# A change to a kernel

A Trainium2 kernel in raw Bass. Each change is traced through the code before it is run; then its result is given, and at the end why.

## The inputs

From the reference program:

~~~python
D_MODEL = 1024
BATCH = 1
SEQ = 256
DEPTH = 2
CHUNK = 64
HEAD_DIM = 64
SWA_HEADS = 8
SWA_KV_HEADS = 2
SWA_GROUP = SWA_HEADS // SWA_KV_HEADS
SWA_WINDOW = 128
SWA_WIN_CHUNKS = (SWA_WINDOW + CHUNK - 1) // CHUNK
RWKV_HEADS = 4
RWKV_W_RANK = 64
RWKV_A_RANK = 64
RWKV_G_RANK = 128
RWKV_GN_EPS = 64e-5
FOX_HEADS = 4
FOX_BLOCK = 128
DSA_HEADS = 4
IDX_HEADS = 4
IDX_DIM = 64
DSA_TOPK_MAX = 256
DSA_BLOCK = 128
D_FF = 2816
N_EXPERTS = 8
TOP_K = 2
D_FF_EXPERT = 1408
N_DENSE = (DEPTH + 1) // 2
N_MOE = DEPTH // 2
N_BRANCHES = 4
DN_ALPHA = (2 * DEPTH) ** 0.25
DN_BETA = (8 * DEPTH) ** -0.25
LN_EPS = 1e-5
ATTN_SCALE = HEAD_DIM ** -0.5
IDX_SCALE = IDX_DIM ** -0.5
IDX_W_SCALE = IDX_HEADS ** -0.5
SWA_Q = SWA_HEADS * HEAD_DIM
SWA_KV = SWA_KV_HEADS * HEAD_DIM
RWKV_W = RWKV_HEADS * HEAD_DIM
FOX_W = FOX_HEADS * HEAD_DIM
DSA_W = DSA_HEADS * HEAD_DIM
MIX_WIDTHS = (SWA_Q, RWKV_W, FOX_W, DSA_W)
MIX_WIDTH = SWA_Q + RWKV_W + FOX_W + DSA_W
D_IN = sum(IN_GROUPS)
def setup_inputs(seed=0):
    out = dict(first_inputs(seed))
    for name, value in second_inputs(seed + 1).items():
        if name != "x":
            out[name + "_2"] = value
    return out
def setup_inputs(seed=0):
    import zlib
    import numpy as np
    out = dict(_drawn_inputs(seed))
    spreads = {}
    factors = {'swa_sinks': 8.0,
     'rwkv_w_up': 8.0,
     'rwkv_a0': 7.995,
     'rwkv_k_k': 8.0,
     'rwkv_k_a': 3.975,
     'rwkv_gn_g': 4.98,
     'rwkv_gn_b': 7.933,
     'gate_bias': 3.769,
     'router_b': 4.769,
     'b_mod_2': 2.89,
     'norm_mix_2': 8.0,
     'moba_q_norm_2': 8.0,
     'moba_k_norm_2': 8.0,
     'moba_out_norm_2': 8.0,
     'diff_q_norm_2': 8.0,
     'diff_k_norm_2': 8.0,
     'diff_lambda_2': 4.545,
     'diff_subln_2': 8.0,
     'norm_ffn_2': 7.114}
    for name, (base, spread) in spreads.items():
        noise = np.random.default_rng([zlib.crc32(name.encode()), seed]).standard_normal(out[name].shape)
        drawn = base * np.exp(spread * noise) if base else spread * noise
        out[name] = __import__('jax').numpy.asarray(drawn.astype(out[name].dtype))
    for name, factor in factors.items():
        out[name] = (out[name] * factor).astype(out[name].dtype)
    return out
~~~

## The kernel

This version passes the check below. Parts that the changes do not touch are left out, as marked.

~~~python
from contextlib import ExitStack, contextmanager
import math
import numpy as np
import concourse.bass as bass
from concourse import mybir
F32 = mybir.dt.float32
U32 = mybir.dt.uint32
I32 = mybir.dt.int32
ALU = mybir.AluOpType
ACT = mybir.ActivationFunctionType
AX = mybir.AxisListType.X
P = 128
D = 1024
KT = D // P
SEQ = 256
NT = SEQ // P
# ... lines 17 to 20 left out
FF = 1408
UNIT_FF = 256
FT = FF // P
STEPS = (FT + 1) // 2
FFN_STEPS = 2 * FF // UNIT_FF
# ... lines 26 to 32 left out
BEFORE_MOE = DEPTH * (13 + 16 + 4) + 3 * FFN_STEPS
# ... lines 34 to 56 left out
FIRST_BANK, PAIR_BANK, SIDE_BANK, LAST_BANK = 2, 3, 0, 1
MOD_HOME = {("ffn1", 0): 0, ("ffn2", 0): 1}
# ... lines 59 to 66 left out
N_PAR = sum(n for _, n in PARAMS)
# ... lines 68 to 87 left out
    def ready(self, kind, *key, back=0):
        value, looped = self.known.value[(kind, key)] if self.known else (1, False)
        if looped:
            step = self.known.per_turn[kind]
            return self.sem(kind), self.turn * step + (value + self.credit(kind) - back * step)
        return self.sem(kind), value
    @contextmanager
    def turns(self, eng, n, inner=None):
        before = dict(self.count)
# ... lines 97 to 108 left out
def build(nc, a, out, known):
    with ExitStack() as ctx:
        S = Signals(nc, ctx, known)
        made, ready = S.made, S.ready
# ... lines 113 to 116 left out
        xT = sb("xT", [P, KT, SEQ])
        oT = sb("oT", [P, 10, SEQ])
        rows = sb("rows", [P, 2, D])
        par = sb("par", [P, DEPTH, sum(n for _, n in PARAMS)])
# ... lines 121 to 127 left out
        ident = sb("ident", [P, P])
# ... lines 129 to 145 left out
        psum = ctx.enter_context(nc.psum_tensor("psum", [P, 8, 512], F32))
        top = [0]
        def view(*shape, parts=P, at=None):
            n = int(np.prod(shape))
            o = top[0] if at is None else at
            if at is None:
                top[0] += n
            assert o + n <= ARENA, (o, n)
            v = arena[0:parts, o:o + n]
            names = "abcde"[:len(shape)]
            if len(shape) > 1:
                v = v.rearrange("p (%s) -> p %s" % (" ".join(names), " ".join(names)),
                                **{k: s for k, s in zip(names, shape)})
            return v
# ... lines 160 to 188 left out
        score, picked, part = view(NT, SEQ), view(2, SEQ), view(SEQ)
# ... lines 190 to 192 left out
        assert top[0] <= gate_at - 5 * D, top[0]
        wb_first = view(5, D, at=gate_at - 5 * D)
        top[0] = 0
        wb_last = view(5, D)
        prod = view(2, 2, 512)
        mergedT = view(KT, SEQ, at=10 * D)
# ... lines 199 to 205 stand in the diff
        xgT, yb = view(KT, WIDE), view(2, 3, 512)
        number, before = view(WIDE), view(P)
        onehot, ranked, assigned = view(NT, 2, N_EXP), view(NT, 2, N_EXP), view(NT, N_EXP)
        rank, over, code = [view(NT, 2) for _ in range(3)]
        most, rounds, rounds_i = view(2), view(2), view(2).bitcast(I32)
        xsil, other = view(3, 256), view(WIDE)
# ... lines 212 to 219 left out
        x_slots = ([ring[:, (i + BEFORE_MOE) % SLOTS, :] for i in range(SLOTS)] + [oT[:, 0:8, :].rearrange("p a b -> p (a b)"),
                                                            xT[:].rearrange("p a b -> p (a b)")] + x_slots)
# ... lines 222 to 312 left out
        def dense_units(name, w1, w3, w2):
            for s in range(FFN_STEPS):
                yield (name, "w1", s), [(0, UNIT_FF, kview(w1)[:, :, s * UNIT_FF:(s + 1) * UNIT_FF])]
                yield (name, "w3", s), [(0, UNIT_FF, kview(w3)[:, :, s * UNIT_FF:(s + 1) * UNIT_FF])]
                yield (name, "w2", s), [(None, D, kview(w2)[:, 2 * s:2 * s + 2, :])]
        def expert_units():
            ks = [a[n][0].rearrange("e (k p) c -> p e k c", p=P) for n in ("exp_w1", "exp_w3")]
            fs = a["exp_w2"][0].rearrange("e (f p) d -> p e f d", p=P)
            for q in range(SETS):
                es_ = slice(SET * q, SET * q + SET)
                for c in range(BLOCKS - 1):
                    for w, src in zip(("w1", "w3"), ks):
# ... lines 325 to 329 left out
                for d in range(2):
                    for j in range(FT):
                        yield ("w2", q, d, j), [(1, 0, 512, fs[:, es_, j, 512 * d:512 * d + 512])]
# ... lines 333 to 337 left out
        def x_landed(u, turn):
            mine = range(u % X_SLOTS, len(x_units), X_SLOTS)
            return turn * (16 * sum(x_dmas(v) for v in mine)) + 16 * sum(x_dmas(v) for v in mine if v <= u)
# ... lines 341 to 432 left out
        def _(pool):
            barrier = barrier_of(pool)
            def step(ins, *key):
                ins.then_inc(*made("pool", *key))
                pool.wait_ge(S.sem("pool"), S.count["pool"])
# ... lines 438 to 440 left out
            step(pool.memset(ident[:], 0.0))
            pool.affine_select(out=ident[:], in_=ident[:], compare_op=ALU.not_equal, fill=1.0, base=0,
                               pattern=[[-1, P]], channel_multiplier=1).then_inc(*made("pool", "ident"))
# ... lines 444 to 470 left out
            for kind in (0, 2):
                for t in range(NT):
                    for half in range(2):
                        c = 2 * t + half
                        lo = max(0, c - 2) * CH if kind == 0 else 0
                        k0 = KEYS[t][0]
                        step(pool.memset(mask[HD * half:HD * half + HD, kind, k0 + lo:k0 + (c + 1) * CH], 0.0))
# ... lines 478 to 488 left out
            def spread_rows(l):
                pool.wait_ge(*ready("dve", "mod_ready", l))
                for i in range(2):
                    col = 16 + 24 * i
                    step(pool.tensor_tensor(g_diag[:, i], ident[:].unsqueeze(1).broadcast_to([P, KT, P]),
# ... lines 494 to 541 left out
        def _(act):
            barrier = barrier_of(act)
            def step(ins, *key):
                ins.then_inc(*made("act", *key))
            def two(v):
                return v.rearrange("p (a b) -> p a b", a=2)
# ... lines 548 to 553 left out
            def keep_mod_rows(l):
                act.wait_ge(*ready("pe_job", "mod_rows", l))
                step(act.copy(mod_rows[0:97, 0:4, :].rearrange("p c f -> p (c f)"),
                              psum[0:97, 0:2, :].rearrange("p b f -> p (b f)")), "mod_kept", l)
                step(act.copy(mod_rows[0:97, 4:6, :].rearrange("p c f -> p (c f)"), psum[0:97, 3, :]), "mod_kept", l)
                act.wait_ge(*ready("act", "mod_kept", l))
                for g in range(4):
                    act.dma_start(mod_turned[12 * g:12 * g + 12, :], mod_rows[32 * g:32 * g + 1]
                                  .rearrange("o c (s f) -> o (c s) f", f=P)).then_inc(*made("mod_turned", l, by=16))
            def transposed(tag, t):
                act.wait_ge(*ready("pe_job", "xt", *tag, t))
                for j in range(2):
# ... lines 566 to 587 stand in the diff
                def xstep(ins, *key):
                    ins.then_inc(*made("x_act", *key))
                def keep_tokens(q):
                    for k in range(0, KT, 2):
                        act.wait_ge(*ready("x_pe", "gather", q, k))
                        xstep(act.copy(xgT[:, k, :], psum[:, 6, 0:WIDE]), "xg", q, k)
                def gate_block(q, c):
# ... lines 595 to 600 left out
                    xstep(act.activation(xsil[:, :, 0:n], psum[:, 3 * (c % 2):3 * (c % 2) + 3, 0:n], ACT.Silu),
                          "silu", q, c)
                def keep_block(q, c):
                    n = min(2, FT - 2 * c)
                    act.wait_ge(*ready("x_pe", "turned", q, c))
                    xstep(act.copy(hT[:, 2 * c:2 * c + n, :], psum[:, 6:6 + n, 0:WIDE]), "hT", q, c)
                def keep_scatter(q):
                    act.wait_ge(*ready("x_pe", "scatterT", q))
                    xstep(act.copy(scatterT[:, 0:2, :], psum[:, 6, :].rearrange("p (a b) -> p a b", a=2)),
                          "scatterT", q)
                    xstep(act.copy(scatterT[:, 2, :], psum[:, 7, 0:SEQ]), "scatterT", q)
                def keep_rows_of(q, d):
                    act.wait_ge(*ready("x_pe", "y", q, d))
                    xstep(act.copy(yb[:, d], psum[:, 3 * d:3 * d + 3, :]), "y", q, d)
# ... lines 615 to 634 left out
            def feed_forward(seg, l):
                dense((seg, l))
                if (seg, l) in MOD_HOME:
                    keep_mod_rows(MOD_HOME[(seg, l)])
            def fill(l, n, banks):
                for _ in range(n):
                    j = filled[0] % FILLS
                    filled[0] += 1
                    bank = psum[:, banks[j % len(banks)], :]
                    act.wait_ge(*ready("pe_job", "fill", l, j))
                    if j >= len(FILL_IN):
                        cp, b = gate_place(j - len(FILL_IN))
                        for i in range(2):
                            c = 2 * cp + i
                            step(act.activation(zb[:, b, c, :], bank[:, i * 256:i * 256 + 256],
                                                ACT.Identity, bias=prm(l, "gate_b", b * KT + c)), "filled", l, j)
                    elif FILL_IN[j] == 2:
                        for g in range(2):
                            for h in range(2):
                                step(act.copy(swa_k[hb(h), g, :], bank[hb(g), 0:256]))
                        step(act.copy(swa_v[:], two(bank[:, 256:512])), "filled", l, j)
                    elif FILL_IN[j] == 11:
                        for h in range(2):
                            step(act.copy(dsa_k[hb(h), :], bank[0:HD, 0:256]))
                            step(act.copy(dsa_ki[hb(h), :], bank[HD:P, 0:256]))
                        token = bank[:, 256:400].rearrange("p (t c) -> p t c", t=NT)
                        step(act.copy(dsa_v[:], token[:, :, 0:HD]))
                        step(act.activation(dsa_wi[:], token[:, :, HD:HD + 4], ACT.Copy, scale=SCALE * 0.5))
                        step(act.copy(forget, token[:, :, HD + 4:HD + 8]), "filled", l, j)
                    else:
                        dst = {0: swa_q[:, 0:2, :], 1: swa_q[:, 2:4, :], 7: fox_q, 8: fox_k, 9: fox_v,
                               10: dsa_q, 12: dsa_qi}[FILL_IN[j]]
                        step(act.copy(dst[:], two(bank)), "filled", l, j)
# ... lines 668 to 684 left out
            def attention(l):
                n = len(UNITS1)
                for i in range(n + 2):
# ... lines 688 to 691 left out
                    if i >= 2:
                        turned(l, i - 2)
            def turned(l, i):
# ... lines 695 to 697 left out
                step(act.copy(PT[:, i % 2], psum[:, 4:6, 0:PACK]), "pt", l, UNITS1[i])
# ... lines 699 to 730 left out
            for l in range(DEPTH):
# ... lines 732 to 736 left out
                for i, dst in ((3, raw[:, 0:2, 1:]), (5, raw[:, 4:6, 1:])):
                    act.wait_ge(*ready("pe_job", "in", l, i))
                    step(act.copy(dst, two(psum[:, RAW_BANK[i], :])), "in", l, i)
                fill(l, 1, (6,))
                if l == 0:
                    act.wait_ge(*ready("pe_job", "par"))
                    step(act.copy(par[:], psum[:, PAR_BANK, 0:DEPTH * P].rearrange("p (l c) -> p l c", l=DEPTH)
                                  [:, :, 0:N_PAR]), "par")
                    step(act.activation(cond[:], cond[:], ACT.Silu), "cond")
# ... lines 746 to 758 left out
                step(act.copy(gv[:], psum[:, 2, :].rearrange("p (a b) -> p a b", a=2)), "g", l)
# ... lines 760 to 768 left out
                for i, t in enumerate((tokV, tokB, tokK)):
                    for g in range(2):
# ... lines 771 to 773 left out
                        for odd in range(2):
                            step(act.copy(t[hb(odd), 4 * g:4 * g + 4, :],
# ... lines 776 to 778 left out
                for lv in range(1, 6):
                    for g in range(2):
                        act.wait_ge(*ready("pe_job", "U", l, lv, g))
                        step(act.copy(U[:, 4 * g:4 * g + 4, :].rearrange("p m c -> p (m c)"),
                                      psum[:, 4 * g, 0:256]), "U", l, lv, g)
                    fill(l, G[4][lv - 1], (6, 7))
                for c in range(NC):
# ... lines 786 to 790 left out
                    step(act.copy(SA[:, c % 2].rearrange("p h v -> p (h v)"), psum[:, 1, 0:P]), "SA", l, c)
                    act.wait_ge(*ready("pe_job", "Y", l, c))
                    step(act.copy(yv[:, :, c * CH:(c + 1) * CH],
# ... lines 794 to 814 left out
                if l == 0:
                    act.wait_ge(*ready("dve", "angles"))
                    for side, sign in ((0, -1.0), (1, 1.0)):
                        step(act.activation(trig_sin[:, :, side, :], two(ang[:, 1, :]), ACT.Sin, scale=sign))
                    step(act.activation(trig_cos[:], two(ang[:, 2, :]), ACT.Sin), "trig")
# ... lines 820 to 848 left out
            def modulate(which, l, t):
# ... lines 850 to 852 left out
                for k in range(4, KT):
                    step(act.activation(xT[:, k, t * P:t * P + P], psum[:, 2 * t + 1, (k - 4) * P:(k - 4) * P + P],
                                        ACT.Identity, scale=modcol[:, l, 8 + 24 * i + k:9 + 24 * i + k],
                                        bias=modcol[:, l, 24 * i + k:24 * i + k + 1]), "modulated", which, l, t)
            def keep_rows(l):
                for i in range(2):
                    act.wait_ge(*ready("pe_job", "spread", l, i))
                    step(act.copy(grow[:, i, :], psum[:, 4 + 2 * i:6 + 2 * i, :].rearrange("p b f -> p (b f)")),
# ... lines 861 to 882 left out
            def keep_values(l, n):
# ... lines 884 to 886 left out
                step(act.copy(vtm[:, :, v0:v0 + 256], psum[:, n % 2, :].rearrange("p (t b) -> p t b", t=2)),
# ... lines 888 to 897 left out
            def keep_probs(l, p):
# ... lines 899 to 902 left out
                step(act.copy(PT2[:, p % 2, 0:nh, :], psum[:, 6:6 + nh, 0:PACK]), "pt2", l, p)
# ... lines 904 to 1014 left out
        def _(pe):
            barrier = barrier_of(pe)
            take = slot_of()
            def job(ins, *key):
                ins.then_inc(*made("pe_job", *key))
# ... lines 1020 to 1025 left out
            def turn(src, tag, t, made_by=None):
                if made_by is not None:
                    pe.wait_ge(*ready("dve", *made_by, t))
                for k in range(KT):
                    ins = pe.transpose(psum[:, 2 * t + k // 4, (k % 4) * P:(k % 4) * P + P],
                                       src[:, t, k * P:k * P + P], ident[:])
# ... lines 1032 to 1051 left out
            def turn_mod(l, bank):
                pe.wait_ge(*ready("mod_turned", l))
                ins = pe.transpose(psum[:, bank, 0:48], mod_turned[0:48, :], ident[0:48, 0:48])
# ... lines 1055 to 1066 left out
            def fill(l, n, banks):
                for _ in range(n):
                    j = filled[0] % FILLS
                    filled[0] += 1
                    bank = banks[j % len(banks)]
                    if bank in fill_in:
                        pe.wait_ge(*ready("act", "filled", l, fill_in[bank]))
                    key = ("in", l, FILL_IN[j]) if j < len(FILL_IN) else ("gate", l, *gate_place(j - len(FILL_IN)))
                    w = unit(*key)
                    if key == ("in", l, 9):
                        for t in range(NT):
                            ins = token_tile(psum[:, bank, t * 256:t * 256 + 256], w, 0, 256, t)
                    elif key in (("in", l, 2), ("in", l, 11)):
                        n_tok = P if key[2] == 2 else HD + 8
                        channel_tile(psum[:, bank, 0:256], w, 0, P)
                        for t in range(NT):
                            ins = token_tile(psum[:, bank, 256 + t * n_tok:256 + (t + 1) * n_tok], w, P, n_tok, t)
                    else:
                        for i in range(2):
                            ins = channel_tile(psum[:, bank, i * 256:i * 256 + 256], w, i * P, P)
                    job(ins, "fill", l, j)
                    used(*key)
                    fill_in[bank] = j
            filled, fill_in = [0], {}
            def channel_tile(dst, w, c0, m, act_t=xT):
                for k in range(KT):
                    ins = pe.matmul(dst, w[:, k * 256 + c0:k * 256 + c0 + m], act_t[:, k, :],
                                    start=(k == 0), stop=(k == KT - 1))
                return ins
            def token_tile(dst, w, c0, n, t, act_t=xT):
                for k in range(KT):
# ... lines 1098 to 1105 stand in the diff
                                            gT[:, s % 2, f * 256 + t * P:f * 256 + t * P + P],
                                            w2[:, f * D + h * 512:f * D + h * 512 + 512],
                                            start=(s == 0 and f == 0), stop=(s == FFN_STEPS - 1 and f == 1))
                return ins
# ... lines 1110 to 1180 stand in the diff
                pe.wait_ge(*ready("dve", "assigned"))
                pe.matmul(psum[:, 5, 0:8], before[:], assigned[:, 0, :], start=True, stop=True)
                pe.matmul(psum[:, 5, 8:16], ones[:], assigned[:, 0, :], start=True, stop=False)
                pe.matmul(psum[:, 5, 8:16], before[:], assigned[:, 1, :], start=False, stop=True)
                pe.matmul(psum[:, 5, 16:24], ones[:], assigned[:, 0, :], start=True, stop=False)
                job(pe.matmul(psum[:, 5, 16:24], ones[:], assigned[:, 1, :], start=False, stop=True), "ranks")
# ... lines 1187 to 1218 left out
                def block(q, c, w):
                    for kp in range(KT // 2):
                        if w == "w1" and kp == 0 and c >= 2:
                            pe.wait_ge(*ready("x_dve", "g", q, c - 2))
                        ins = spread_unit((w, q, c, kp), 2 * kp, (3 * (c % 2), 256 * (w == "w3")), 256)
                        xjob(ins, "unit", w, q, c, kp)
                    S.also("x_pe", "h1" if w == "w1" else "h3", q, c)
# ... lines 1226 to 1236 left out
                def turn_block(q, c):
                    n = min(2, FT - 2 * c)
                    pe.wait_ge(*ready("x_dve", "g", q, c))
                    for f in range(n):
                        free_bank(6 + f, "x_act", "hT", q, c, after="x_dve")
                        for r in range(3):
                            ins = pe.transpose(psum[:, 6 + f, r * P:r * P + P], hx[:, c % 2, r, f * P:f * P + P],
                                               ident[:])
                    xjob(ins, "turned", q, c)
                def turn_scatter(q):
                    pe.wait_ge(*ready("x_dve", "scatter", q))
                    for r in range(3):
                        if r != 1:
                            free_bank(6 + r // 2, "x_act", "scatterT", q)
                        for t in range(NT):
                            o = (r % 2) * 256 + t * P
                            ins = pe.transpose(psum[:, 6 + r // 2, o:o + P], scatter[:, t, r * P:r * P + P], ident[:])
                    xjob(ins, "scatterT", q)
                def down_unit(q, d, j):
# ... lines 1256 to 1261 left out
                    slot = xunit("w2", q, d, j)
# ... lines 1263 to 1267 left out
                    xjob(ins, "unit", "w2", q, d, j)
# ... lines 1269 to 1278 left out
                with S.turns(pe, n_rounds):
# ... lines 1280 to 1283 left out
                    for q in range(SETS):
                        block(q, 0, "w1")
# ... lines 1286 to 1288 left out
                        block(q, 0, "w3")
                        block(q, 1, "w1")
                        turn_block(q, 0)
                        block(q, 1, "w3")
                        block(q, 2, "w1")
                        turn_block(q, 1)
                        block(q, 2, "w3")
                        block(q, 3, "w1")
                        turn_block(q, 2)
                        block(q, 3, "w3")
                        turn_scatter(q)
                        block(q, 4, "w1")
                        turn_block(q, 3)
                        block(q, 4, "w3")
# ... lines 1303 to 1335 left out
            def scores(l, i, u):
# ... lines 1337 to 1340 left out
                for h in range(2):
                    hd = 2 * hp + h
                    four = slice(HD * h, HD * h + 4)
                    head = ident[four, HD * h + hd:HD * h + hd + 1]
# ... lines 1345 to 1367 left out
            def turn_probs(l, i, u):
# ... lines 1369 to 1371 left out
                for h in range(2):
                    for o in range(0, PACK, P):
                        ins = pe.transpose(psum[:, 4 + h, o:o + P], Sm[:, i % 4, h, o:o + P], ident[:])
# ... lines 1375 to 1400 left out
            def project(l, n):
# ... lines 1402 to 1406 left out
                for t in range(NT):
                    ins = token_tile(psum[:, n % 2, t * 256:t * 256 + 256], w, 0, 256, t)
                job(ins, "in2", l, i)
                used("in2", l, i)
            def turn_heads(l, n):
# ... lines 1412 to 1416 left out
                for ct in range(2):
                    for t in range(NT):
                        ins = pe.transpose(psum[:, 2, ct * 256 + t * P:ct * 256 + t * P + P],
                                           tq[:, b, t * 256 + ct * P:t * 256 + ct * P + P], ident[:])
                job(ins, "qt", l, i)
                turned_last[:] = [("qt", l, i)]
            def turn_outs(l, p):
                pe.wait_ge(*ready("dve", "om", l, p))
                pe.wait_ge(*ready("act", *turned_last[0]))
                for t in range(NT):
                    ins = pe.transpose(psum[:, 2, t * P:t * P + P], om[:, p, t, :], ident[:])
# ... lines 1428 to 1442 left out
            def turn_probs2(l, p):
# ... lines 1444 to 1446 left out
                for h in range(2 if p < 4 else 1):
                    for o in range(0, PACK, P):
                        ins = pe.transpose(psum[:, 6 + h, o:o + P], Sm2[:, p % 4, h, o:o + P], ident[:])
# ... lines 1450 to 1485 left out
            for l in range(DEPTH):
                if l == 0:
                    pe.wait_ge(*ready("pool", "ident"))
# ... lines 1489 to 1514 left out
                if l == 0:
                    pe.wait_ge(S.sem("param"), N_PARAM_LOADS * 16)
                    for i in range(DEPTH):
                        ins = pe.transpose(psum[:, PAR_BANK, i * P:i * P + N_PAR], par_rows[0:N_PAR, i, :],
                                           ident[0:N_PAR, 0:N_PAR])
# ... lines 1520 to 1545 left out
                def token_copy(i, g):
# ... lines 1547 to 1551 left out
                    for cc in range(2):
                        for ct in range(2):
                            c = 2 * g + cc
                            ins = pe.transpose(psum[0:CH, (3, 7)[g], cc * 256 + ct * P:cc * 256 + ct * P + P],
                                               src[:, ct, c * CH:(c + 1) * CH], ident[:])
# ... lines 1557 to 1651 left out
                for t in range(NT):
                    ins = pe.transpose(psum[0:4, 2, t * P:t * P + P], forget[:, t, :], ident[:])
# ... lines 1654 to 1689 left out
                else:
                    normalised(0)
                    normalised(1)
                    for t in range(NT):
                        for k in range(KT):
                            ins = pe.matmul(psum[:, 4, t * 8:t * 8 + 8], xT[:, k, t * P:t * P + P], router[:, k, :],
# ... lines 1696 to 1699 left out
            for l in range(DEPTH):
# ... lines 1701 to 1705 left out
                for t in range(NT):
                    turn_scaled("mix", l, t)
                    modulated("mix", l, t)
                    for n in range(2):
                        if t == 0:
                            first.append(unit("in2", l, ORDER2[n]))
                        ins = token_tile(psum[:, n, t * 256:t * 256 + 256], first[n], 0, 256, t)
# ... lines 1713 to 1789 left out
        def _(dve):
            barrier = barrier_of(dve)
            def step(ins, *key):
                ins.then_inc(*made("dve", *key))
                dve.wait_ge(S.sem("dve"), S.count["dve"])
# ... lines 1795 to 1798 left out
            def free(ins, *key):
                ins.then_inc(*made("dve", *key))
            def two(v):
                return v.rearrange("p (a b) -> p a b", a=2)
            def norm_sums(src, t, *key):
                for h in range(2):
                    free(dve.bn_stats(stat[:, t, h, :], src[:, t, h * 512:h * 512 + 512]))
                dve.wait_ge(S.sem("dve"), S.count["dve"])
                step(dve.bn_aggr(mv[:, t, :], stat[:, t, :, :].rearrange("p h s -> p (h s)")), "var", *key, t)
            def norm_rows(src, t, *key):
                dve.wait_ge(*ready("act", "sd", *key, t))
                step(dve.reciprocal(rs[:, t:t + 1], sd[:, t:t + 1]))
                step(dve.scalar_tensor_tensor(out=x[:, t, :], in0=src[:, t, :], scalar=mv[:, t, 0:1],
                                              in1=rows[:, 0, :], op0=ALU.subtract, op1=ALU.mult))
                step(dve.scalar_tensor_tensor(out=x[:, t, :], in0=x[:, t, :], scalar=rs[:, t:t + 1],
                                              in1=rows[:, 1, :], op0=ALU.mult, op1=ALU.add), "ln", *key, t)
            def mod_columns(l, bank):
                dve.wait_ge(*ready("pe_job", "mod_columns", l))
                step(dve.tensor_tensor(modcol[:, l, :], psum[:, bank, 0:48], prm(l, "b_mod", 0, 48), ALU.add))
# ... lines 1818 to 1821 left out
            def modulation(l, first, end):
                for m in range(first, end):
                    j, k = 2 * (m // KT), m % KT
                    for i in (j, j + 1):
                        w = modw[:, i % 3, k * UNIT:(k + 1) * UNIT]
                        if k == 0:
                            dve.wait_ge(*ready("modw%d" % (i % 3), l, i))
                            free(dve.tensor_scalar(pmod[:, i, :], w, cond[:, 0:1], None, ALU.mult))
                        else:
                            dve.wait_ge(S.sem("dve"), S.count["dve"] - 1)
                            free(dve.scalar_tensor_tensor(out=pmod[:, i, :], in0=w, scalar=cond[:, k:k + 1],
                                                          in1=pmod[:, i, :], op0=ALU.mult, op1=ALU.add),
                                 "mod", l, i)
            def weight_sums(key, s):
                for w in ("w1", "w3"):
                    dve.wait_ge(*ready("slot%d" % ring_place[key, w, s], "unit", key, w, s))
# ... lines 1838 to 1861 stand in the diff
                        every = KT * MOD_UNITS // 2
                        modulation(MOD_HOME[key], every * i // n_some, every * (i + 1) // n_some)
                n_some = 2 * FFN_STEPS - 2
                weight_sums(key, 1)
# ... lines 1866 to 1872 stand in the diff
                    dve.wait_ge(*ready("pe_job", "P26", *key, s))
                    dve.wait_ge(*ready("dve", "g", *key, s - 1))
                    step(dve.tensor_tensor(hh[:, 0:2, :], two(psum[:, PAIR_BANK, :]),
                                           part[:].unsqueeze(1).broadcast_to([P, 2, UNIT_FF]), ALU.add), "C11", *key, s)
                    dve.wait_ge(*ready("pe_job", "P75", *key, s))
                    step(dve.tensor_tensor(hh[:, 2, :], hh[:, 1, :], psum[:, SIDE_BANK, UNIT_FF:2 * UNIT_FF], ALU.add))
                    step(dve.tensor_tensor(hh[:, 1:4:2, :], hh[:, 1:3, :], psum[:, SIDE_BANK, 0:UNIT_FF].unsqueeze(1)
                                           .broadcast_to([P, 2, UNIT_FF]), ALU.add), "C22", *key, s)
                    if s + 1 < FFN_STEPS:
                        weight_sums(key, s + 1)
                    else:
                        some_modulation(2 * s - 1)
                    dve.wait_ge(*ready("pe_job", "P34", *key, s))
                    step(dve.tensor_tensor(hh[:, 1:3, :], hh[:, 1:3, :], two(psum[:, LAST_BANK, :]), ALU.add),
                         "C21", *key, s)
# ... lines 1888 to 1895 stand in the diff
                dve.wait_ge(*(ready("pe_job", "sum", *key) if t == 0 else ready("pe_job", "down", *key, FFN_STEPS - 1)))
                for h in range(2):
                    xh = x[:, t, h * 512:h * 512 + 512]
                    ys = psum[:, 4 + 2 * t + h, :]
                    if seg == "ffn1":
# ... lines 1901 to 1906 left out
            def experts():
# ... lines 1908 to 1951 left out
                def gate_block(q, c):
                    n, o = (256, 256) if c < BLOCKS - 1 else (P, P)
                    dve.wait_ge(*ready("x_act", "silu", q, c))
                    dve.wait_ge(*ready("x_pe", "h3", q, c))
                    if c >= 2:
                        dve.wait_ge(*ready("x_pe", "turned", q, c - 2))
# ... lines 1958 to 2011 left out
            def scores_in(l, i, u):
# ... lines 2013 to 2024 left out
                if kind == "swa":
                    sink = sinks[:, l, 2 * hp:2 * hp + 2].unsqueeze(1).broadcast_to([P, NT, 2])
                    step(dve.tensor_tensor(mx[:, b], mx[:, b], sink, ALU.max))
                    step(dve.tensor_tensor(es[:, b], sink, mx[:, b], ALU.subtract))
                step(dve.tensor_scalar(nm[:, b], mx[:, b], -1.0, None, ALU.mult), "nm", l, u)
            def probs(l, i, u):
# ... lines 2031 to 2036 left out
                for qt, (k0, nk) in enumerate(KEYS):
                    s = Sm[:, i % 4, :, k0:k0 + nk]
                    free(dve.tensor_tensor(s, s, rc[:, b, qt, :].unsqueeze(2).broadcast_to([P, 2, nk]),
                                           ALU.mult), "p", l, u)
            def outs(l, i, u):
# ... lines 2042 to 2044 left out
                free(dve.tensor_copy(oT[:, tile, :], psum[:, 6, 0:SEQ]), "o", l, u)
            def choose(qt, half):
                k0, nk = KEYS[qt]
                rounds_of = TOPK // 16
                for rnd in range(rounds_of * half, rounds_of * (half + 1)):
# ... lines 2050 to 2052 left out
                if half:
                    left = picked[:, (TOPK // 8 - 1) % 2, 0:nk]
                    step(dve.tensor_tensor(part[:, 0:nk], left, score[:, qt, 0:nk], ALU.is_equal))
                    step(dve.tensor_scalar(dsa_bias[:, k0:k0 + nk], part[:, 0:nk], NEG, None, ALU.mult))
# ... lines 2057 to 2067 left out
            def head_sums(l, n):
# ... lines 2069 to 2071 left out
                free(dve.tensor_reduce(ss8[:, b], tsq[:, b, :].rearrange("p (h d) -> p h d", d=HD), AX, ALU.add),
# ... lines 2073 to 2078 left out
            def heads(l, n):
# ... lines 2080 to 2090 left out
                for t in range(NT):
                    qr = tq[:, b, t * 256:t * 256 + 256].rearrange("p (h d) -> p h d", d=HD)
                    rt = rope[:, 0, t].rearrange("p h a b -> p h (a b)")
                    for side in range(2):
                        free(dve.tensor_tensor(rope[:, 1, t, :, side, :],
# ... lines 2096 to 2098 left out
                    free(dve.tensor_tensor(rt, qr[:, :, 0:2 * ROPE_HALF],
# ... lines 2100 to 2105 left out
            def masked(l, p):
# ... lines 2107 to 2115 left out
                for qt, (k0, nk) in enumerate(KEYS):
                    free(dve.tensor_reduce(mx[:, p % 2, qt, :], s[:, :, k0:k0 + nk], AX, ALU.max))
                dve.wait_ge(S.sem("dve"), S.count["dve"])
                step(dve.tensor_scalar(nm[:, p % 2], mx[:, p % 2], -1.0, None, ALU.mult), "nm2", l, p)
            def differ(l, p):
# ... lines 2121 to 2124 left out
                for qt, (k0, nk) in enumerate(KEYS):
                    s = Sm2[:, p % 4, :, k0:k0 + nk]
                    free(dve.scalar_tensor_tensor(out=s[:, 0, :], in0=s[:, 1, :], scalar=cf[:, p % 2, qt:qt + 1],
                                                  in1=s[:, 0, :], op0=ALU.mult, op1=ALU.add), "p2", l, p)
            def out_sums(l, p):
# ... lines 2130 to 2134 left out
                free(dve.tensor_tensor(den_sq[:, b, 0:m], den_p, den_p, ALU.mult))
                free(dve.tensor_reduce(os4[:, b, 0:m], usq[:, b].rearrange("p (s d) -> p s d", d=d), AX, ALU.add))
                dve.wait_ge(S.sem("dve"), S.count["dve"])
                free(dve.scalar_tensor_tensor(out=os4[:, b, 0:m], in0=den_sq[:, b, 0:m], scalar=RMS_EPS * d,
                                              in1=os4[:, b, 0:m], op0=ALU.mult, op1=ALU.add), "outsum", l, p)
            def norm_outs(l, p):
# ... lines 2141 to 2145 left out
                free(dve.tensor_tensor(om[:, p].rearrange("p t (h d) -> p (t h) d", d=d),
                                       psum[:, 3, 256 * b:256 * b + 256].rearrange("p (s d) -> p s d", d=d),
                                       ro4[:, b, 0:m].unsqueeze(2).broadcast_to([P, m, d]), ALU.mult), "om", l, p)
            for l in range(DEPTH):
                step(dve.memset(raw[:, :, 0:1], 0.0))
                for i in (4, 6):
                    dve.wait_ge(*ready("pe_job", "in", l, i))
                    step(dve.tensor_copy(raw[:, i - 2 if i == 4 else i:(i - 2 if i == 4 else i) + 2, 1:],
                                         two(psum[:, RAW_BANK[i], :])), "in", l, i)
# ... lines 2155 to 2160 left out
                step(dve.tensor_tensor(mix[:], raw[:, :, 0:SEQ], raw[:, :, 1:], ALU.subtract))
# ... lines 2162 to 2171 left out
                step(dve.tensor_tensor(Wp[:], L[:], sw[:], ALU.subtract), "decay", l)
# ... lines 2173 to 2194 left out
                step(dve.tensor_tensor(kp[:], two(psum[:, 4, :]), v, ALU.mult), "bonus", l)
                both = tri[:].rearrange("p a b -> p (a b)").unsqueeze(1).broadcast_to([P, 2, P])
                for c in range(NC):
                    dve.wait_ge(*ready("pe_job", "gram", l, c))
                    for i, dst in enumerate((AB, GR)):
                        free(dve.tensor_tensor(dst[:, 2 * c:2 * c + 2].rearrange("p m a b -> p m (a b)"),
                                               two(psum[:, (0, 1, 4, 5)[c], 256 * i:256 * i + 256]), both, ALU.mult))
# ... lines 2202 to 2447 left out
~~~

## The check

Each version is built for the chip and then run in the instruction-level simulator with its race detector on. The run must end, and the outputs must be finite and agree with the reference within bounds. A version can fail by a data race, a semaphore race, a deadlock, NaN or inf, wrong values, a read of memory that it has not written, or a refusal by the build. The simulator fills memory that was never written with NaN and refuses most reads of bytes that still belong to an earlier tile. The race detector takes semaphore waits and drains, with what follows from them, as order. Queue order serves between TensorE's matmuls and transposes, except in the row-tile case below; on another engine it does not order a compute instruction's write after an earlier compute instruction's read, whatever the distance. It also counts as data races, when nothing orders them, two engines on one PSUM bank and 32-partition quadrant, reads included; two matmuls from different row tiles of one tiling mode into one bank and quadrant; and two Pool instructions in which different Q7 cores both read or both write the same 16 partitions, the cores being counted from each operand's start partition. A wait on an engine's compute instruction covers its earlier compute instructions. Most reads of SBUF or PSUM bytes last written under another tensor's name are refused, padding included.

## Change 1, to the kernel above

~~~diff
--- before.py
+++ after.py
@@ -199,7 +199,7 @@
         top[0] = 0
         gT = view(2, 512)
         wsum1, wsum2, wsum4 = view(4, UNIT_FF), view(4, UNIT_FF), view(4, UNIT_FF)
-        part, hh, hidden = view(UNIT_FF), view(4, UNIT_FF), view(NT, UNIT_FF)
+        part, hh = view(UNIT_FF), view(4, UNIT_FF)
         assert top[0] <= 8192
         xsum = oT[:, 0:8, :].rearrange("p a b -> p (a b)").rearrange("p (i k t) -> p i k t", i=4, k=4)
         top[0] = 0
@@ -566,22 +566,15 @@
                     step(act.copy(xT[:, 4 * j:4 * j + 4, t * P:t * P + P],
                                   psum[:, 2 * t + j, :].rearrange("p (a b) -> p a b", a=4)), "xt", *tag, t)
             def dense(key):
-                def keep_hidden(s):
-                    act.wait_ge(*ready("pe_job", "turned", *key, s))
-                    if s >= 2:
-                        act.wait_ge(*ready("pe_job", "down", *key, s - 2))
-                    step(act.copy(gT[:, s % 2, :], psum[:, FIRST_BANK, :]), "gT", *key, s)
                 act.wait_ge(*ready("pe_job", "h1", *key, 0))
-                step(act.activation(hh[:, 0:4:2, :], two(psum[:, 0, :]), ACT.Silu), "silu", *key, 0)
+                step(act.activation(hh[:, 0:2, :], two(psum[:, 0, :]), ACT.Silu), "silu", *key, 0)
                 for s in range(1, FFN_STEPS):
                     act.wait_ge(*ready("pe_job", "P1", *key, s))
                     if s >= 2:
                         act.wait_ge(*ready("dve", "C11", *key, s - 1))
                     step(act.copy(part[:], psum[:, FIRST_BANK, 0:UNIT_FF]), "P1", *key, s)
-                    keep_hidden(s - 1)
                     act.wait_ge(*ready("dve", "C21", *key, s))
-                    step(act.activation(hh[:, 0:4:2, :], hh[:, 0:4:2, :], ACT.Silu), "silu", *key, s)
-                keep_hidden(FFN_STEPS - 1)
+                    step(act.activation(hh[:, 0:2, :], hh[:, 0:2, :], ACT.Silu), "silu", *key, s)
             def experts():
                 act.wait_ge(*ready("dve", "rounds"))
                 n_rounds = act.value_load(rounds_i[0:1, 0:1], min_val=1, max_val=3)
@@ -1098,8 +1091,9 @@
                     ins = pe.matmul(dst, act_t[:, k, t * P:t * P + P], w[:, k * 256 + c0:k * 256 + c0 + n],
                                     start=(k == 0), stop=(k == KT - 1))
                 return ins
-            def down(key, s, w2, tiles=(0, 1), fs=(0, 1)):
-                for f in fs:
+            def down(key, s, w2, tiles=(0, 1)):
+                pe.wait_ge(*ready("dve", "g", *key, s))
+                for f in range(2):
                     for t in tiles:
                         for h in range(2):
                             ins = pe.matmul(psum[:, 4 + 2 * t + h, :],
@@ -1110,71 +1104,63 @@
             def downed(ins, key, s):
                 job(ins, "down", *key, s)
                 used(key, "w2", s)
-            def product(bank, half, a_blk, b_blk):
-                dst = psum[:, bank, half * UNIT_FF:half * UNIT_FF + UNIT_FF]
-                for k in range(4):
-                    ins = pe.matmul(dst, a_blk[:, k, :], b_blk[:, k, :], start=(k == 0), stop=(k == 3))
+            def product(bank, half, weights, tokens):
+                for f in range(2):
+                    dst = psum[:, bank, half * 256 + f * P:half * 256 + f * P + P]
+                    for k in range(4):
+                        ins = pe.matmul(dst, weights[:, k, f * P:f * P + P], tokens[:, k, :],
+                                        start=(k == 0), stop=(k == 3))
                 return ins
             def first_step(key, hand_over):
                 wt = [unit(key, w, 0) for w in ("w1", "w3")]
                 for t in range(NT):
                     hand_over(t)
                     for i in range(2):
-                        ins = token_tile(psum[:, i, t * 256:t * 256 + 256], wt[i], 0, 256, t)
+                        for f in range(2):
+                            for k in range(KT):
+                                ins = pe.matmul(psum[:, i, f * 256 + t * P:f * 256 + t * P + P],
+                                                wt[i][:, k * 256 + f * P:k * 256 + f * P + P],
+                                                xT[:, k, t * P:t * P + P], start=(k == 0), stop=(k == KT - 1))
                         if t == 1:
                             job(ins, ("h1", "h3")[i], *key, 0)
                             used(key, ("w1", "w3")[i], 0)
-            def turn_hidden(key, s):
-                pe.wait_ge(*ready("dve", "g", *key, s))
-                if s < FFN_STEPS - 1:
-                    pe.wait_ge(*ready("act", "P1", *key, s + 1))
-                for f in range(2):
-                    for t in range(NT):
-                        o = f * 256 + t * P
-                        ins = pe.transpose(psum[:, FIRST_BANK, o:o + P], hidden[:, t, f * P:f * P + P], ident[:])
-                job(ins, "turned", *key, s)
             def dense(key, hand_over):
                 first_step(key, hand_over)
-                a11, a12, a21, a22 = [xT[:, 4 * (i % 2):4 * (i % 2) + 4, P * (i // 2):P * (i // 2) + P]
+                x11, x12, x21, x22 = [xT[:, 4 * (i // 2):4 * (i // 2) + 4, P * (i % 2):P * (i % 2) + P]
                                       for i in range(4)]
                 w2 = unit(key, "w2", 0)
                 last = FFN_STEPS - 1
                 for s in range(1, FFN_STEPS):
                     w1, w3 = [unit(key, w, s).rearrange("p (k c) -> p k c", k=KT) for w in ("w1", "w3")]
-                    job(product(FIRST_BANK, 0, a11, w1[:, 0:4, :]), "P1", *key, s)
+                    if s >= 2:
+                        pe.wait_ge(*ready("act", "P1", *key, s - 1))
+                    job(product(FIRST_BANK, 0, w1[:, 0:4, :], x11), "P1", *key, s)
                     if s >= 2:
                         pe.wait_ge(*ready("dve", "C11", *key, s - 1))
-                    product(PAIR_BANK, 0, a12, w1[:, 4:8, :])
+                    product(PAIR_BANK, 0, w1[:, 4:8, :], x21)
                     pe.wait_ge(*ready("dve", "xsums", *key))
                     pe.wait_ge(*ready("dve", "wsums", key, s))
-                    job(product(PAIR_BANK, 1, xsum[:, 1], wsum2), "P26", *key, s)
+                    job(product(PAIR_BANK, 1, wsum2, xsum[:, 1]), "P26", *key, s)
                     used(key, "w1", s)
                     if s >= 2:
                         pe.wait_ge(*ready("dve", "C22", *key, s - 1))
                     else:
                         pe.wait_ge(*ready("act", "silu", *key, 0))
-                    product(SIDE_BANK, 1, xsum[:, 2], w3[:, 0:4, :])
-                    job(product(SIDE_BANK, 0, xsum[:, 0], wsum1), "P75", *key, s)
-                    turn_hidden(key, s - 1)
-                    job(product(LAST_BANK, 1, a22, wsum4), "P4", *key, s)
-                    job(product(LAST_BANK, 0, xsum[:, 3], w3[:, 4:8, :]), "P34", *key, s)
+                    product(SIDE_BANK, 1, w3[:, 0:4, :], xsum[:, 2])
+                    job(product(SIDE_BANK, 0, wsum1, xsum[:, 0]), "P75", *key, s)
+                    pe.wait_ge(*(ready("dve", "C21", *key, s - 1) if s >= 2 else ready("dve", "g", *key, 0)))
+                    product(LAST_BANK, 1, w3[:, 4:8, :], xsum[:, 3])
+                    job(product(LAST_BANK, 0, wsum4, x22), "P34", *key, s)
                     used(key, "w3", s)
-                    pe.wait_ge(*ready("act", "gT", *key, s - 1))
                     if s < last:
                         downed(down(key, s - 1, w2), key, s - 1)
                     else:
                         down(key, s - 1, w2, (0,))
                     w2_old, w2 = w2, unit(key, "w2", s)
-                down(key, last - 1, w2_old, (1,), (0,))
-                turn_hidden(key, last)
+                job(down(key, last, w2, (0,)), "sum", *key)
                 if key in MOD_HOME:
                     add_mod(MOD_HOME[key])
-                else:
-                    downed(down(key, last - 1, w2_old, (1,), (1,)), key, last - 1)
-                pe.wait_ge(*ready("act", "gT", *key, last))
-                job(down(key, last, w2, (0,)), "sum", *key)
-                if key in MOD_HOME:
-                    downed(down(key, last - 1, w2_old, (1,), (1,)), key, last - 1)
+                downed(down(key, last - 1, w2_old, (1,)), key, last - 1)
                 downed(down(key, last, w2, (1,)), key, last)
             def experts():
                 pe.wait_ge(*ready("pool", "numbers"))
@@ -1838,24 +1824,24 @@
                 w1, w3 = [ring[:, ring_place[key, w, s], :].rearrange("p (k c) -> p k c", k=KT) for w in ("w1", "w3")]
                 if s >= 2:
                     dve.wait_ge(*ready("pe_job", "P75", *key, s - 1))
-                step(dve.tensor_tensor(wsum1[:], w3[:, 0:4, :], w1[:, 0:4, :], ALU.subtract))
-                free(dve.tensor_tensor(w3[:, 0:4, :], w3[:, 4:8, :], w3[:, 0:4, :], ALU.subtract))
-                step(dve.tensor_tensor(wsum2[:], w3[:, 4:8, :], wsum1[:], ALU.subtract))
+                step(dve.tensor_tensor(wsum1[:], w3[:, 0:4, :], w3[:, 4:8, :], ALU.add))
+                free(dve.tensor_tensor(w3[:, 0:4, :], w1[:, 0:4, :], w3[:, 0:4, :], ALU.subtract))
+                step(dve.tensor_tensor(wsum2[:], wsum1[:], w1[:, 0:4, :], ALU.subtract))
                 if s >= 2:
-                    dve.wait_ge(*ready("pe_job", "P4", *key, s - 1))
+                    dve.wait_ge(*ready("pe_job", "P34", *key, s - 1))
                 free(dve.tensor_tensor(wsum4[:], w1[:, 4:8, :], wsum2[:], ALU.subtract), "wsums", key, s)
             def token_sums(key):
-                a11, a12, a21, a22 = [xT[:, 4 * (i % 2):4 * (i % 2) + 4, P * (i // 2):P * (i // 2) + P]
+                x11, x12, x21, x22 = [xT[:, 4 * (i // 2):4 * (i // 2) + 4, P * (i % 2):P * (i % 2) + P]
                                       for i in range(4)]
                 if key[0] == "ffn1":
                     dve.wait_ge(*ready("act", "xt", "f1", 0, 1))
                 else:
                     dve.wait_ge(*ready("act", "modulated", "ffn", key[1], 1))
                     dve.wait_ge(*ready("dve", "modulated", "ffn", key[1], 1))
-                step(dve.tensor_tensor(xsum[:, 0], a21, a22, ALU.add))
-                free(dve.tensor_tensor(xsum[:, 2], a11, a21, ALU.subtract))
-                step(dve.tensor_tensor(xsum[:, 1], xsum[:, 0], a11, ALU.subtract))
-                free(dve.tensor_tensor(xsum[:, 3], a12, xsum[:, 1], ALU.subtract), "xsums", *key)
+                step(dve.tensor_tensor(xsum[:, 0], x12, x11, ALU.subtract))
+                free(dve.tensor_tensor(xsum[:, 2], x22, x12, ALU.subtract))
+                step(dve.tensor_tensor(xsum[:, 1], x22, xsum[:, 0], ALU.subtract))
+                free(dve.tensor_tensor(xsum[:, 3], x21, xsum[:, 1], ALU.subtract), "xsums", *key)
             def dense(key):
                 def some_modulation(i):
                     if key in MOD_HOME and i < n_some:
@@ -1866,7 +1852,7 @@
                 token_sums(key)
                 dve.wait_ge(*ready("act", "silu", *key, 0))
                 dve.wait_ge(*ready("pe_job", "h3", *key, 0))
-                free(dve.tensor_tensor(hidden[:], hh[:, 0:4:2, :], two(psum[:, 1, :]), ALU.mult), "g", *key, 0)
+                free(dve.tensor_tensor(two(gT[:, 0, :]), hh[:, 0:2, :], two(psum[:, 1, :]), ALU.mult), "g", *key, 0)
                 some_modulation(0)
                 for s in range(1, FFN_STEPS):
                     dve.wait_ge(*ready("act", "P1", *key, s))
@@ -1888,8 +1874,11 @@
                     if s + 1 < FFN_STEPS:
                         some_modulation(2 * s - 1)
                     dve.wait_ge(*ready("act", "silu", *key, s))
-                    dve.wait_ge(*ready("pe_job", "turned", *key, s - 1))
-                    free(dve.tensor_tensor(hidden[:], hh[:, 0:4:2, :], hh[:, 1:4:2, :], ALU.mult), "g", *key, s)
+                    if s >= 2:
+                        dve.wait_ge(*ready("pe_job", "down", *key, s - 2))
+                    free(dve.tensor_tensor(gT[:, s % 2, :].rearrange("p (f t c) -> p t f c", f=2, t=NT),
+                                           hh[:, 0:2, :].rearrange("p t (f c) -> p t f c", f=2),
+                                           hh[:, 2:4, :].rearrange("p t (f c) -> p t f c", f=2), ALU.mult), "g", *key, s)
                     some_modulation(2 * s)
             def add_dense(seg, l, t):
                 key = (seg, l)
~~~

### Trace

**Step 1. Hunks in order.**
- Arena: `hidden`, the last view of its group, goes. The offsets of `gT`, `wsum*`, `part` and `hh` stay.
- ACT `dense`: `keep_hidden` goes (waits on "turned" and "down", signal "gT"). Silu runs on `hh[:, 0:2]`.
- PE `down`: `fs` goes and a wait on dve "g" s is added.
- PE `product`: weights become the stationary operand, tokens the moving one, in two f blocks. `first_step` likewise. `turn_hidden` goes.
- PE `dense`: new blocks x11..x22, new waits for banks 2 and 1, job "P4" gone, new tail.
- DVE: new `wsum*` and `xsum` formulas, the P4 wait becomes P34, and `g` is written straight into `gT`.

**Step 2. Does the algebra still give the product?** Left matrix: A11 = w1 k0:4, A12 = w1 k4:8, A21 = w3 k0:4, A22 = w3 k4:8. Right matrix: x11 (k low, t0), x12 (k low, t1), x21 (k high, t0), x22 (k high, t1). The wanted results are C11 = h1 t0, C12 = h1 t1, C21 = h3 t0, C22 = h3 t1.
- `wsum1` = A21+A22 = S1; w3[0:4] = A11-A21 = S3; `wsum2` = S1-A11 = S2; `wsum4` = A12-S2 = S4.
- `xsum` 0 = x12-x11 = T1; 2 = x22-x12 = T3; 1 = x22-T1 = T2; 3 = x21-T2 = -T4.

Products: P1 = A11·x11 in bank 2; P2 = A12·x21 in PAIR half 0; P6 = S2·T2 in PAIR half 1; P7 = S3·T3 in SIDE half 1; P5 = S1·T1 in SIDE half 0; -P4 = A22·(-T4) in LAST half 1; P3 = S4·x22 in LAST half 0.

The unchanged DVE sums give hh0 = P1+P2 = C11 and hh1 = P1+P6. Then hh2 = hh1+P7, hh3 = hh2+P5 = C22, and hh1 gains P5 and then P3, which is C12. Finally hh2 gains -P4, which is C21. All four match, and silu on hh0, hh1 covers h1 of both token tiles.

**Step 3. Layouts.** `product` writes `half*256 + f*P`, so each hh row is (f, c) with channels on the partitions. `down` reads `gT[:, s % 2, f * 256 + t * P ...]`, that is (f, t, c).
- For s>=1 the output view `"p (f t c) -> p t f c"` is [128,2,2,128], with steps 128, 256, 1. The inputs have shape t, f, c, and h1 t meets h3 t.
- For s=0 the bank holds `f * 256 + t * P`. `two(psum[:, 1, :])` and `hh[:, 0:2, :]` are both [128,2,256] in (f, t c) order, as `two(gT[:, 0, :])` is.

The output has three free dims. The Trainium skill's page on DVE scalar operands names three 3-D patterns for the tensor_tensor layout, and its SBUF page gives step and count pairs up to 4-D, so this fits. Only one input of the s=0 instruction is in PSUM.

**Step 4. Accumulation flags.** In bank 0 of `first_step`, each 128-column group runs k=0..7 to its end before the next starts. A later start clears written-bits, not data (the Trainium skill's PSUM page), and no group stays open. `product` is likewise sequential. Banks 4 to 7 start only at s=0, f=0, with one group per bank.

**Step 5. PSUM banks across engines.**
- Bank 2: at s=1, hand-over and predecessors are as before. For s>=2, `pe.wait_ge(*ready("act", "P1", *key, s - 1))` precedes the write, and ACT's copy is the only reader.
- Bank 3: wait on C11 s-1, unchanged.
- Bank 0: act silu 0 at s=1, then C22 s-1.
- Bank 1: at s=1 the reader of h3 is DVE's g 0, and PE waits for g 0. At s=2..10 the reader is C21 s-1, and PE waits for it.

The banks close.

**Step 6. Weight sums.** DVE calls `weight_sums(key, s + 1)` in trip s. `wsum1` and `wsum2` were read by P75 s and the earlier P26 s, so the P75 wait covers both. `wsum4` is now read by P34 s, and the wait names P34. In-place w3[0:4] follows a `step`, so its earlier read has completed. `wsum2` no longer reads w3. PE's P7 comes after "wsums", the last of the four. `used(key, "w1", s)` follows P26, hence follows DVE's reads of w1.

Could waiting for P34 s close a cycle? PE needs C22 s-1, C21 s-1 and "wsums" s for it, all earlier on DVE. No cycle arises.

**Step 7. gT.** At s=2, DVE waits for down 0, which PE issues in trip 1. At s=10 it waits for down 8, the last `downed` in the loop (s=9<10). Down 9 is never awaited by g. PE's down s-1 needs g s-1, from DVE's preceding trip. DVE's own rewrite of a half follows `ready("dve", "g", *key, s - 1)` in C11. For the next dense call, g 0 waits for h3 0, which is later on PE than the last down. ACT no longer touches gT.

Could g 0 hit an older arena tenant? The PE and ACT waits cover those engines; a Pool or DMA tenant would lie in omitted lines, which cannot be settled. DVE already writes the adjoining `wsum1` earlier than this.

**Step 8. hh and part.** C11 s overwrites hh0, hh1 after g s-1. ACT silu s waits for C21 s, and g s waits for silu s. ACT now writes hh1 rather than hh2 at s=0, after h1 0; in the previous dense call, g 10 precedes down 10 on PE, which precedes this h1. `part` keeps its C11 s-1 wait.

**Step 9. Tail.** s=10: down 9 on tile 0 with no job. Then down 10 tile 0 gives "sum", then `add_mod`, down 9 tile 1 and down 10 tile 1. Each bank sees steps 9 then 10, with stop at 10. `add_mod` puts rows in banks 0, 1, 3 (from `keep_mod_rows`). The last readers there are C11, C22 and C21 of s=10, all before g 10, which `down(key, last, w2, (0,))` awaited. ACT's last read of bank 2 precedes silu 10, which also precedes g 10. "down" 9 and 10 are counted in order, and `add_dense` waits for "sum" or down 10.

**Step 10. Removed waits.** "turned", "gT" and "P4" have no printed users left among the dense keys; the "turned" waits in experts are x_pe signals. The loss of act "gT" before down 0 costs nothing: PE has already waited for silu 0 and g 0. Token sums read only xT and earlier xsum blocks, and xsum 0 is a `step` before xsum 1, as xsum 1 is before xsum 3.

**Step 11. Weighing.** No fault follows from the printed lines. The riskiest new access is DVE's direct write of `gT[:, s % 2]` against PE's reads, closed by `dve.wait_ge(*ready("pe_job", "down", *key, s - 2))`. The remaining doubt is an unseen arena tenant or an unseen use of `hidden`. The forecast is a pass.

Verdict before the run: it passes the check (chance of passing: 88 in 100).

### Result

The version passed the check. It also gave the right result on a Trainium2 chip.

## Why change 1 passed

A near version failed with a data race:

~~~text
PsumBankConflict: PSUM bank conflict (core 0): PE WRITE(psum) and the earlier Activation READ(psum) both use PSUM bank 2, partitions 0-31, and nothing orders them: the earlier instruction is Activation instruction #227 and engine PE is only synchronized with Activation instructions through #226.
Prior Instruction I-2182 : ACT TensorCopy wait:S[pe_job]>=129 out=[dt.float32@arena_set+4096:[[27700, 128], [1, 256]]] in=[dt.float32@psum_set+1024:[[4096, 128], [1, 256]]]  update:S[act]++1
[cut]
~~~

From that version to this one:

~~~diff
--- before.py
+++ after.py
@@ -1133,4 +1133,6 @@
                 for s in range(1, FFN_STEPS):
                     w1, w3 = [unit(key, w, s).rearrange("p (k c) -> p k c", k=KT) for w in ("w1", "w3")]
+                    if s >= 2:
+                        pe.wait_ge(*ready("act", "P1", *key, s - 1))
                     job(product(FIRST_BANK, 0, w1[:, 0:4, :], x11), "P1", *key, s)
                     if s >= 2:
~~~

The fragile place is PSUM bank 2. PE rewrites it each trip through `product(FIRST_BANK, 0, w1[:, 0:4, :], x11)`, while ACT empties it with `step(act.copy(part[:], psum[:, FIRST_BANK, 0:UNIT_FF]), "P1", *key, s)`. The change removes `turn_hidden` and PE's wait on act "gT", which had ordered ACT's earlier P1 read before the next product. The new line `pe.wait_ge(*ready("act", "P1", *key, s - 1))` restores that order for s >= 2.

The near version lacks exactly this wait. Its message gives an ACT copy of 256 columns from PSUM element 1024, which is bank 2, into arena element 4096. `gT` (1024) plus three `wsum` views (3 * 1024) puts `part` there, so the reader is the P1 copy. #226 is likely silu 0 and #227 the P1 copy of s=1. The message does not name the PE instruction; it is likely the s=2 product. The C11 wait comes only after that product.

The rule is in the message and in the Trainium skill's PSUM page: two engines on one bank and quadrant need ordering. The other risks close as well: the seven products sum to C11, C12, C21 and C22, and `gT` reuse waits for "down" s-2.

The trace in hindsight. The forecast was right. Step 5 decided it: it quoted the act "P1" s-1 wait and named ACT's copy as the bank's reader, which is the pair behind the near failure. Recounted: FFN_STEPS is 11, so the last s is 10 and its `gT` wait names down 8; the seven products and the sums in step 2 hold. Step 5's "hand-over and predecessors are as before" for s=1, step 7's doubt about an earlier arena tenant and step 9's banks for `add_mod` rested partly on left-out lines. The pass settles the arena and `hidden` doubts for the simulator, and the chip gave the right result.

To carry over. When a change removes a stage that shared a PSUM bank, list the waits that went with it and check that the next TensorE write to the bank still waits for the other engine's last read.
